# A change to a kernel

A Trainium2 kernel in raw Bass. Each change is traced through the code before it is run; then its result is given, and at the end why.

## The inputs

From the reference program:

~~~python
D_MODEL = 1024
BATCH = 1
SEQ = 256
DEPTH = 2
BRANCH_WIDTH = 512
N_BRANCHES = 3
SWA_Q_HEADS = 8
SWA_KV_HEADS = 2
SWA_GROUP = SWA_Q_HEADS // SWA_KV_HEADS
SWA_HEAD_DIM = BRANCH_WIDTH // SWA_Q_HEADS
WINDOW = 128
N_BUCKETS = 32
MAX_DISTANCE = 128
CONV_CHANNELS = BRANCH_WIDTH
CONV_WIDTH = 31
MLA_HEADS = 8
MLA_Q_RANK = 256
MLA_KV_RANK = 128
MLA_NOPE_DIM = 64
MLA_ROPE_DIM = 32
MLA_V_DIM = BRANCH_WIDTH // MLA_HEADS
ROPE_THETA = 10000.0
Q_BLOCK = 128
D_FF = 4 * D_MODEL
EPS = 1e-6
NEG_INF = -1e30
IN_SPLIT_SIZES = (
    SWA_Q_HEADS * SWA_HEAD_DIM,
    SWA_KV_HEADS * SWA_HEAD_DIM,
    SWA_KV_HEADS * SWA_HEAD_DIM,
    2 * CONV_CHANNELS,
    MLA_Q_RANK,
    MLA_KV_RANK,
    MLA_ROPE_DIM,
    N_BRANCHES * D_MODEL,
)
IN_COLS = sum(IN_SPLIT_SIZES)
IN_SPLIT_POINTS = tuple(sum(IN_SPLIT_SIZES[: i + 1]) for i in range(len(IN_SPLIT_SIZES) - 1))
DEPTH_2 = 1
GRID_W = 64
CTX_LEN = 256
H_RET = 4
RET_DK = 128
RET_DV = 128
RET_W = H_RET * RET_DV
def setup_inputs(seed=0):
    out = dict(first_inputs(seed))
    for name, value in second_inputs(seed + 1).items():
        if name != "x":
            out[name + "_2"] = value
    return out
def setup_inputs(seed=0):
    import zlib
    import numpy as np
    out = dict(_drawn_inputs(seed))
    spreads = {}
    factors = {'swa_sinks': 5.902,
     'g_q_norm': 4.025,
     'g_kv_norm': 3.303,
     'b_conv_ln': 3.579,
     'norm_mix_post_2': 4.203,
     'norm_ffn_post_2': 6.246,
     'gdn_a_log_2': 2.812,
     'ret_gn_w_2': 4.008,
     'gdn_norm_w_2': 4.677}
    for name, (base, spread) in spreads.items():
        noise = np.random.default_rng([zlib.crc32(name.encode()), seed]).standard_normal(out[name].shape)
        drawn = base * np.exp(spread * noise) if base else spread * noise
        out[name] = jnp.asarray(drawn.astype(out[name].dtype))
    for name, factor in factors.items():
        out[name] = (out[name] * factor).astype(out[name].dtype)
    return out
~~~

## The kernel

This version passes the check below. Parts that the changes do not touch are left out, as marked.

~~~python
from contextlib import ExitStack
import numpy as np
import concourse.bass as bass
import concourse.mybir as mybir
ALU = mybir.AluOpType
ACT = mybir.ActivationFunctionType
AX = mybir.AxisListType
F32 = mybir.dt.float32
I32 = mybir.dt.int32
F32R = mybir.dt.float32r
P = 128
D = 1024
T = 256
KT = D // P
LAYERS = 2
# ... lines 16 to 22 left out
CHUNK = 4096
SLOTS = 4
# ... lines 25 to 92 left out
def tables():
# ... lines 94 to 114 left out
    for n in range(7):
        b = 1 << n
        pair = (i[:, None] // (2 * b)) == (i[None, :] // (2 * b))
# ... lines 118 to 127 left out
    put("cos2", np.cos(ang).astype(np.float32).reshape(2, P, 64).transpose(1, 0, 2).reshape(P, 128))
    put("sin2", np.sin(ang).astype(np.float32).reshape(2, P, 64).transpose(1, 0, 2).reshape(P, 128))
# ... lines 130 to 138 stand in the diff
def at(l, per_layer, n):
    return l * per_layer + n
def build(nc, stream, experts, params_once, params_layer, consts, positions, ctx_t, x_t, small, wt_rows, out):
    with ExitStack() as ctx:
        def sb(name, shape, dt=F32):
            return ctx.enter_context(nc.sbuf_tensor(name, shape, dt))
        def sem(name):
            return ctx.enter_context(nc.semaphore(name))
# ... lines 147 to 150 left out
        def placed(name, at_, dims, dt=F32R):
            return nc.alloc_sbuf_tensor_at(name, [P, *dims], dt, offset=mem_at + 4 * at_)
# ... lines 153 to 159 left out
        def carve(at_, *dims):
            n = int(np.prod(dims))
            v = arena[:, at_:at_ + n]
            if len(dims) == 1:
                return v
# ... lines 165 to 171 stand in the diff
        ckvT = carve(10240, 2, T)
        csq = carve(24568, 3, T)
# ... lines 174 to 176 left out
        yT = carve(15872, 12, T)
# ... lines 178 to 185 left out
        hx = carve(26112, KT, T)
        sq_in = carve(26112, KT, T)
        ARENA_AT = SLOTS * CHUNK
        slot_raw = [placed(f"slot_{n}", CHUNK * n, [CHUNK], F32) for n in range(SLOTS)]
        slot_lo = [placed(f"slot_{n}_rest", CHUNK * n, [CHUNK]) for n in range(SLOTS)]
        w_hi = placed("weights_rounded", ARENA_AT + 16384, [3, CHUNK // 2])
        hm_hi = placed("h_mlp_rounded", ARENA_AT + 26112, [KT, T])
        hm_lo = placed("h_mlp_rest", ARENA_AT + 23552, [KT, T])
        ff_hi = placed("ff_rounded", ARENA_AT, [FF_TILES, T])
# ... lines 195 to 200 stand in the diff
        bias = sb("bias", [P, HEADS, 384])
        rope_at = -(-nc.sbuf_base // 32) * 32
# ... lines 203 to 229 left out
        landed = [sem(f"chunk_landed_{s}") for s in range(SLOTS)]
        used = [sem(f"chunk_used_{s}") for s in range(SLOTS)]
        full = [sem(f"bank_full_{b}") for b in range(2)]
        free = [sem(f"bank_free_{b}") for b in range(2)]
# ... lines 234 to 244 left out
        s_bs = sem("bias_rows_stored")
# ... lines 246 to 249 left out
        s_h = sem("h_ready")
# ... lines 251 to 255 left out
        s_rot = sem("rotary_done")
# ... lines 257 to 263 left out
        s_pv = sem("heads_done")
        s_y = sem("y_copied")
# ... lines 266 to 268 left out
        s_yc = sem("y_conv_ready")
        s_mg = sem("merged_ready")
        s_st = sem("sums_of_squares_full")
        s_hd = sem("hidden_ready")
        s_hh = sem("hidden_rounded")
# ... lines 274 to 279 stand in the diff
            def __init__(self, eng, s):
# ... lines 281 to 288 left out
        def bank_of(name):
            return PAIR_AT[name] % 2
        def pair(name):
            return ps[:, bank_of(name), :].rearrange("p (h t) -> p h t", h=2)
        def wait_free(eng, name, l):
            eng.wait_ge(free[bank_of(name)], at(l, BANK_PAIRS, PAIR_AT[name] // 2 + 1))
        def wait_read(eng, name, l):
            eng.wait_ge(free[bank_of(name)], at(l, BANK_PAIRS, PAIR_AT[name] // 2 + 2))
        def wait_full(eng, name, l):
            eng.wait_ge(full[bank_of(name)], at(l, BANK_PAIRS, PAIR_AT[name] // 2 + 1))
        def wait_chunk(pe, l, c):
            pe.wait_ge(landed[c % SLOTS], at(l, 16 * LAYER_CHUNKS // SLOTS, 16 * (c // SLOTS + 1)))
# ... lines 301 to 305 left out
        ORDER = [LAYER_AT + c for c in range(LAYERS * LAYER_CHUNKS)]
# ... lines 307 to 311 left out
        far = carve(10752, 2 * C // 8, 2 * C)
# ... lines 313 to 319 stand in the diff
                pe.wait_ge(s_reach, 2 if i < 2 else 3)
                m = near if i < 2 else far
                m = m.rearrange("p q k -> p (q k)")
                for j in range(QG):
                    o = (QG * (i if i < 2 else i - 2) + j) * 512
                    mm = nc.tensor.matmul(ps[N_BUCKETS * j:N_BUCKETS * (j + 1), 2 + i, :], bias_w[:, :], m[:, o:o + 512], start=True, stop=True)
                mm.then_inc(s_bf, 1)
        def copy_bias_tile(act, i):
            act.wait_ge(s_bf, i + 1)
            nc.scalar.copy(bias_tile(i), ps[:, 2 + i, :]).then_inc(s_bc, 1)
        def store_bias(sp):
            sp.wait_ge(s_bc, 6)
            rows = bias_rows.rearrange("(q g) h k -> q (g h) k", g=QG)
            for j in range(QG):
                for i in range(6):
                    src = bias_tile(i)[N_BUCKETS * j:N_BUCKETS * (j + 1), :]
                    if i < 2:
                        q0 = 4 * (QG * i + j)
                        dst = rows[q0:q0 + 4, :, 0:128].rearrange("q g k -> g q k")
                        sp.dma_start(dst, src.rearrange("p (q k) -> p q k", q=4)).then_inc(s_bs, 16)
                    else:
                        q0 = 2 * (QG * (i - 2) + j)
                        dst = rows[q0:q0 + 2, :, 128:384].rearrange("q g k -> g q k")
                        sp.dma_start(dst, src.rearrange("p (q k) -> p q k", q=2)).then_inc(s_bs, 16)
        def load_bias(sp):
            sp.wait_ge(s_bs, 16 * 6 * QG)
# ... lines 346 to 560 left out
        def second_tensor(pe):
# ... lines 562 to 564 left out
            def mul(o, lhs, rhs, start, stop, **kw):
                mm = nc.tensor.matmul(o, lhs, rhs, start=start, stop=stop, **kw)
                if pend and start and not stop:
                    mm.then_inc(used[pend.pop()], 1)
                return mm
            def take():
                c = chunk_at[0]
                chunk_at[0] += 1
                pe.wait_ge(landed[c % SLOTS], 16 * (c // SLOTS + 1))
                return slot_raw[c % SLOTS][:, :]
            def spent():
                assert not pend
                pend.append((chunk_at[0] - 1) % SLOTS)
            def done(mm, name):
                mm.then_inc(full2[b2(name)], 1)
# ... lines 580 to 991 left out
        def second_scalar(act):
# ... lines 993 to 1193 left out
            for i in range(4):
                got(act, f"wo{i}")
                A(sq_post[:, 2 * i:2 * i + 2, :], bank2(f"wo{i}", 2), ACT.Square, scale=0.5).then_inc(E_("squares"), 1)
# ... lines 1197 to 1209 left out
        def experts_scalar(act, link):
            A = nc.scalar.activation
            act.wait_ge(E_("tables_full"), 1)
            A(rw[:, 0, :, :], ps[:, 2, 0:P].rearrange("p (t e) -> p t e", t=2), ACT.Exp, scale=-1.0).then_inc(E_("router_exp"), 1)
            for i in range(4):
                act.wait_ge(E_("turned"), i + 1)
                nc.scalar.copy(h2_hi[i // 2][:, 512 * (i % 2):512 * (i % 2) + 512], ps[:, 4 + i, :]).then_inc(E_("h2_rounded"), 1)
# ... lines 1217 to 1221 left out
            def copy_hidden(dst, bank, n):
                act.wait_ge(E_("hidden_turned"), n)
                nc.scalar.copy(dst, ps[:, bank, 0:256].rearrange("p (k s) -> p k s", k=2)).then_inc(E_("hidden_copied"), 1)
            for t in range(2):
                copy_hidden(hidT[:, t, :, :], t, t + 1)
            def copy_gathered(g, i):
                act.wait_ge(E_("gathered"), 4 * g + i + 1)
                nc.scalar.copy(xg[g % 2][:, 2 * i:2 * i + 2, :], ps[:, 1, :].rearrange("p (k s) -> p k s", k=2)).then_inc(E_("gathered_copied"), 1)
            for i in range(4):
                copy_gathered(0, i)
            for i in range(UNITS):
# ... lines 1233 to 1241 left out
                for half in range(2):
# ... lines 1243 to 1245 left out
                    nc.scalar.copy(y_hi[:, 512 * half:512 * half + 512], ps[:, 2 + half, :]).then_inc(E_("y_by_scalar"), 1)
# ... lines 1247 to 1255 left out
            for half in range(2):
                A(y_norm[:, 0, 512 * half:512 * half + 512], ps[:, 4 + half, :], ACT.Identity, scale=y_scale[:, 0:1]).then_inc(E_("y_by_scalar"), 1)
# ... lines 1258 to 1260 left out
        def sync_tail(sp):
            for s in range(SLOTS):
                sp.wait_ge(used[s], NCHUNK // SLOTS + 1)
# ... lines 1264 to 1293 left out
        def second_vector(dve):
            link = Step(dve, E_("vector_step_2"))
            tt, ts, stt = nc.vector.tensor_tensor, nc.vector.tensor_scalar, nc.vector.scalar_tensor_tensor
# ... lines 1297 to 1423 left out
            for n, (q, s, d) in enumerate(RET_STEPS):
# ... lines 1425 to 1435 left out
                dst = r_prev[d][d if q == 0 else 1 - d]
# ... lines 1437 to 1670 left out
            for i in range(4):
                dve.wait_ge(E_("h2_rounded"), i + 1)
                o = slice(512 * (i % 2), 512 * (i % 2) + 512)
                tt(h2_lo[i // 2][:, o], ps[:, 4 + i, :], h2_hi[i // 2][:, o].bitcast(F32), ALU.subtract).then_inc(E_("h2_rest"), 1)
# ... lines 1675 to 1707 left out
            def hidden(dst, src, bank, weight, n):
                dve.wait_ge(E_("silu_done"), n)
                if weight is None:
                    tt(dst, src, ps[:, bank, 256:512], ALU.mult).then_inc(E_("expert_hidden_ready"), 1)
                else:
                    stt(dst, src, weight, ps[:, bank, 256:512], ALU.mult, ALU.mult).then_inc(E_("expert_hidden_ready"), 1)
# ... lines 1714 to 1778 left out
            for i in range(UNITS):
# ... lines 1780 to 1786 left out
                for half in range(2):
                    dve.wait_ge(E_("y_by_scalar"), 2 * i + half + 1)
                    o = slice(512 * half, 512 * half + 512)
                    tt(y_lo[:, o], ps[:, 2 + half, :], y_hi[:, o].bitcast(F32), ALU.subtract).then_inc(E_("y_by_vector"), 1)
# ... lines 1791 to 1805 left out
        def _(sp):
# ... lines 1807 to 1811 left out
            for i, chunk in enumerate(ORDER):
                sp.wait_ge(used[i % SLOTS], i // SLOTS + 1)
                sp.dma_start(slot_raw[i % SLOTS][:, :], stream[chunk]).then_inc(landed[i % SLOTS], 16)
# ... lines 1815 to 1817 left out
                    load_bias(sp)
# ... lines 1819 to 1824 stand in the diff
            ones_m = ones[:, :]
            for s_ in (*used, *free):
                pe.sem_inc(s_, 1)
            pending = []
            def mul(o, lhs, rhs, start, stop):
                mm = nc.tensor.matmul(o, lhs, rhs, start=start, stop=stop)
                if pending and start and not stop:
                    mm.then_inc(used[pending.pop()], 1)
                return mm
            def spent(chunk):
                assert not pending
                pending.append(chunk % SLOTS)
            pe.wait_ge(s_ones, 1)
            for l in range(LAYERS):
                def tiles(name, chunk, offset, lhs_cols, rhs, nk, half, rows=slice(0, P)):
                    for k in range(nk):
                        o = offset + k * lhs_cols
                        mm = mul(pair(name)[rows, half, :], slot_raw[chunk % SLOTS][:, o:o + lhs_cols], rhs(k), k == 0, k == nk - 1)
                    return mm
                def done(mm, name, chunk=None):
                    mm.then_inc(full[bank_of(name)], 1)
# ... lines 1846 to 1857 left out
                for i in range(2):
                    wait_free(pe, f"q{i}", l)
                    for j in range(2):
                        mm = tiles(f"q{i}", 0, (2 * i + j) * 1024, P, gained, KT, j)
                    done(mm, f"q{i}")
# ... lines 1863 to 1869 stand in the diff
                for t in range(2):
                    for k in range(KT):
                        mm = nc.tensor.matmul(pair("kv")[:, 1, t * P:(t + 1) * P], hx[:, k, t * P:(t + 1) * P],
                                              slot_raw[1][:, 1024 + k * P:1024 + (k + 1) * P], start=(k == 0), stop=(k == KT - 1))
                done(mm, "kv")
                wait_free(pe, "cq", l)
                tiles("cq", 1, 2048, P, h, KT, 0)
# ... lines 1877 to 1915 left out
                def scores(n):
# ... lines 1917 to 1925 left out
                    if n == 8:
                        pe.wait_ge(s_rot, at(l, 1, 1))
# ... lines 1928 to 1940 left out
                def weigh(n):
                    hd = n % HEADS
                    pe.wait_ge(s_pt, at(l, 16, n + 1))
                    if n >= 4 and n % 2 == 0:
                        pe.wait_ge(s_y, at(l, 8, n // 2 - 1))
# ... lines 1946 to 1949 left out
                    nc.tensor.matmul(y[:, 0:P], v(0), pT[:, n % 2, 0:P], start=True, stop=True)
# ... lines 1951 to 2022 stand in the diff
                    else:
                        nc.tensor.matmul(o, hi, x_hi, start=start, stop=False)
                    mm = nc.tensor.matmul(o, hi, x_lo, start=False, stop=False)
                    if first and n:
                        mm.then_inc(s_wu, 1)
                    return nc.tensor.matmul(o, lo, x_hi, start=False, stop=stop)
                for i in range(16):
# ... lines 2030 to 2032 left out
                    wait_free(pe, f"up{i}", l)
# ... lines 2034 to 2040 stand in the diff
                    done(mm, f"up{i}")
                    if i % 2 == 1:
                        spent(c)
                    if i == 1:
                        pe.wait_ge(s_sq, at(l, 9, 9))
                        for k in range(KT):
                            mm = mul(ps[:, SUM_BANK, 0:T], ones_m, sq_mlp[:, k, :], k == 0, k == KT - 1)
# ... lines 2048 to 2066 left out
        def gate_conv_var(act, l):
# ... lines 2068 to 2072 left out
            mm.then_inc(s_yc, 1)
        @block.scalar
        def _(act):
            link = Step(act, a_chain)
            for l in range(LAYERS):
# ... lines 2078 to 2089 left out
                if l == 0:
                    act.wait_ge(s_load, 16 * 4)
                    nc.scalar.activation(csil[:, :, 0], vec[:, VP["c"]:VP["c"] + 8], ACT.Exp, scale=-1.0)
                    nc.scalar.activation(csil[:, :, 1], vec[:, VP["c_ctx"]:VP["c_ctx"] + 8], ACT.Exp, scale=-1.0).then_inc(s_sil, 1)
                wait_full(act, "kv", l)
                nc.scalar.copy(kv[:, :, :], pair("kv")).then_inc(free[bank_of("kv")], 1)
# ... lines 2096 to 2099 left out
                nc.scalar.activation(csq[:, 0:2, :], pair("cq"), ACT.Square).then_inc(s_cq, 1)
                nc.scalar.copy(cqT[:, :, :], pair("cq")).then_inc(free[bank_of("cq")], 1)
                wait_full(act, "ckv", l)
                nc.scalar.activation(csq[:, 2, :], pair("ckv")[:, 0, :], ACT.Square).then_inc(s_cq, 1)
                nc.scalar.copy(ckvT[:, 0, :], pair("ckv")[:, 0, :])
                link(nc.scalar.copy(ckvT[64:96, 1, :], pair("ckv")[64:96, 1, :]))
                act.sem_inc(free[bank_of("ckv")], 1)
# ... lines 2107 to 2110 left out
                for i in range(4):
# ... lines 2112 to 2117 left out
                    nc.scalar.activation(tanh_g[:, i % 2, :], pair(f"u{i}")[:, 1, :], ACT.Tanh, scale=0.5).then_inc(s_tg, 1)
                if l == 0:
                    act.wait_ge(s_ang, 1)
# ... lines 2121 to 2126 stand in the diff
                    act.sem_inc(free[bank_of(f"qup{i}")], 1)
                    act.sem_inc(s_up, 1)
                for i in range(4):
                    wait_full(act, f"kup{i}", l)
                    link(nc.scalar.copy(kcat[0:64, 2 * i:2 * i + 2, :], pair(f"kup{i}")[0:64]))
                    act.sem_inc(free[bank_of(f"kup{i}")], 1)
                    act.sem_inc(s_up, 1)
                for t in range(2):
                    wait_full(act, f"vup{t}", l)
# ... lines 2136 to 2150 stand in the diff
                        mm = nc.scalar.activation(probs[:, n % 3, a:e], probs[:, n % 3, a:e], ACT.Exp,
                                                  bias=nmax[:, n % 3, t:t + 1], accum_out=esum[:, n % 3, t:t + 1])
# ... lines 2153 to 2155 left out
                def copy_turned(n):
                    act.wait_ge(s_tf, at(l, 16, n + 1))
                    if n >= 2:
                        act.wait_ge(s_pv, at(l, 16, n - 1))
                    nc.scalar.copy(pT[:, n % 2, :], ps[:, T_BANK + n % 2, 0:384]).then_inc(s_pt, 1)
                def copy_y(m):
# ... lines 2162 to 2195 stand in the diff
                for i in range(16):
                    wait_full(act, f"up{i}", l)
                    if i >= 2:
                        act.wait_ge(s_hd, at(l, 16, i - 1))
                    nc.scalar.activation(relu[:, i % 2, :], ps[:, bank_of(f"up{i}"), :], ACT.Relu).then_inc(free[bank_of(f"up{i}")], 1)
                    wait_read(act, f"up{i}", l)
                    nc.scalar.activation(ff_hi[:, 2 * i:2 * i + 2, :], relu[:, i % 2, :].rearrange("p (h t) -> p h t", h=2), ACT.Square).then_inc(s_hh, 1)
# ... lines 2203 to 2208 left out
        def _(dve):
            link = Step(dve, v_chain)
            tt, ts, stt = nc.vector.tensor_tensor, nc.vector.tensor_scalar, nc.vector.scalar_tensor_tensor
# ... lines 2212 to 2218 left out
            def bias_masks():
# ... lines 2220 to 2237 left out
                tt(bias_w[:, :].rearrange("p (g h) -> p g h", g=QG), own[:, :].rearrange("p (o h) -> p o h", o=1).broadcast_to([P, QG, HEADS]),
                   group[:, :].rearrange("p (g o) -> p g o", o=1).broadcast_to([P, QG, HEADS]), ALU.mult).then_inc(s_reach, 1)
# ... lines 2240 to 2272 left out
            for l in range(LAYERS):
# ... lines 2274 to 2279 left out
                def q_scaled(i):
                    wait_full(dve, f"q{i}", l)
                    tt(qT[:, 2 * i:2 * i + 2, :], pair(f"q{i}"), over_tokens(2), ALU.mult).then_inc(free[bank_of(f"q{i}")], 1)
# ... lines 2283 to 2288 left out
                z.then_inc(s_h, 1)
# ... lines 2290 to 2295 left out
                def glu(i):
                    dve.wait_ge(s_tg, at(l, 4, i + 1))
                    stt(upad[:, i, CONV_W - 1:], tanh_g[:, i % 2, :], 1.0, pair(f"u{i}")[:, 0, :], ALU.add, ALU.mult).then_inc(free[bank_of(f"u{i}")], 1)
# ... lines 2299 to 2302 left out
                ts(stat[:, 0, :], pair("c_norm")[:, 0, :], 1.0 / 256, EPS, ALU.mult, ALU.add)
                link(ts(stat[:, 1, :], pair("c_norm")[:, 1, :], 1.0 / 128, EPS, ALU.mult, ALU.add))
                dve.sem_inc(free[bank_of("c_norm")], 1)
                nc.vector.reciprocal(stat[:, :, :], stat[:, :, :]).then_inc(s_var, 1)
                dve.wait_ge(s_std, at(l, 3, 2))
                for k in range(2):
                    stt(cqT[:, k, :], cqT[:, k, :], L_(l, "g_q", k), stat[:, 0, :], ALU.mult, ALU.mult)
# ... lines 2310 to 2315 stand in the diff
                def wide(a, n):
                    return a.rearrange("p (o t) -> p o t", o=1).broadcast_to([32, n, T])
# ... lines 2318 to 2332 left out
                dve.sem_inc(s_rot, 1)
                taps = [(k, w) for w in range(CONV_W) for k in range(4)]
                tap_at = [0]
                def conv_steps(n):
                    for k, w in taps[tap_at[0]:tap_at[0] + n]:
                        u = upad[:, k, w:w + T]
                        tap = half_w[:, k * CONV_W + w:k * CONV_W + w + 1]
                        if w == 0:
                            z = ts(conv[:, k, :], u, tap, L_(l, "b_dw", k), ALU.mult, ALU.add)
                        else:
                            z = stt(conv[:, k, :], u, tap, conv[:, k, :], ALU.mult, ALU.add)
                        if k == 3:
                            link(z)
                        tap_at[0] += 1
                def soften(n):
# ... lines 2348 to 2355 left out
                    scale = 64 ** -0.5 if n < 8 else 96 ** -0.5
# ... lines 2357 to 2366 left out
                def normalise(n):
# ... lines 2368 to 2372 left out
                    for t, (a, e) in enumerate(SEG):
                        z = ts(probs[:, n % 3, a:e], probs[:, n % 3, a:e], esum[:, n % 3, t:t + 1], None, ALU.mult)
                    z.then_inc(s_pn, 1)
# ... lines 2376 to 2392 stand in the diff
                nc.vector.reciprocal(stat[:, 0, :], stat[:, 0, :]).then_inc(s_var, 1)
                dve.wait_ge(s_std, at(l, 3, 3))
# ... lines 2395 to 2433 stand in the diff
                    rest_half(i + 3)
# ... lines 2435 to 2437 left out
                for n in range(19, 34):
# ... lines 2439 to 2441 left out
                    if n in (21, 25, 29, 33):
                        wait_full(dve, f"down{i}", l)
                        xs = xT[:, 2 * i:2 * i + 2, :]
                        y = relu[:, i % 2, :].rearrange("p (h t) -> p h t", h=2)
                        tt(y, pair(f"down{i}"), over_tokens(2), ALU.mult).then_inc(free[bank_of(f"down{i}")], 1)
                        wait_read(dve, f"down{i}", l)
                        tt(xs, xs, y, ALU.add).then_inc(s_end, 1)
# ... lines 2449 to 2466 left out
def _features(w, first, count, width=P):
    return [_tiles(w, np.arange(first + i * width, first + (i + 1) * width)) for i in range(count)]
def _layer_stream(w_in, w_q_up, w_kv_up, w_branch, w_out, w_up, w_down):
    r = np.arange
    parts = [_tiles(w_in, np.concatenate([r(64 * j, 64 * j + 64), r(64 * (j + 4), 64 * (j + 4) + 64)])) for j in range(4)]
    parts += _features(w_in, 512, 1) + _features(w_in, 640, 1) + _features(w_in, 1792, 2)
    c2 = _features(w_in, 2048, 1) + [_tiles(w_in, r(2176, 2208))]
    c2 += [_tiles(w_q_up, r(96 * h, 96 * h + 96)) for h in range(8)]
    c2 += [_tiles(w_kv_up, r(128 * h, 128 * h + 64)) for h in range(8)]
    c2 += [_tiles(w_kv_up, np.concatenate([r(128 * h + 64, 128 * h + 128) for h in range(8)]))]
# ... lines 2477 to 2485 stand in the diff
    r = np.arange
    S = 2064
    parts = [_tiles(w_in, r(0, 512)), _tiles(w_in, r(512, 1024))]
    parts += _features(w_in, 1024, 8)
    rest = [_tiles(w_in, r(S, S + 512))]
    rest += _features(w_in, S + 1024, 4) + _features(w_in, S + 512, 4) + _features(w_in, S + 1536, 4)
# ... lines 2492 to 2498 left out
def arrays_of(i):
# ... lines 2500 to 2507 left out
    gate = np.concatenate([a["w_gate_2"][0], a["w_sh_gate_2"]])
# ... lines 2509 to 2552 left out
~~~

## The check

Each version is built for the chip and then run in the instruction-level simulator with its race detector on. The run must end, and the outputs must be finite and agree with the reference within bounds. A version can fail by a data race, a semaphore race, a deadlock, NaN or inf, wrong values, a read of memory that it has not written, or a refusal by the build. The simulator fills memory that was never written with NaN and refuses most reads of bytes that still belong to an earlier tile.

## Change 1, to the kernel above

~~~diff
--- before.py
+++ after.py
@@ -130,9 +130,15 @@
     return t
 PAIRS = (["q0", "q1", "kv", "cq", "ckv"] + ["u0", "u1", "c_norm", "u2", "u3"]
          + [f"qup{i}" for i in range(4)] + [f"kup{i}" for i in range(4)] + ["vup0", "vup1"]
-         + [f"gate{i}" for i in range(12)][:10] + ["conv_mean", "gate10", "conv_var", "gate11"]
-         + [f"branch{i}" for i in range(12)] + [f"out{i}" for i in range(4)]
+         + [f"gate{i}" for i in range(10)] + [f"branch{i}" for i in range(4)]
+         + ["gate10", "conv_mean", "gate11", "conv_var"] + [f"branch{i}" for i in range(4, 12)] + [f"out{i}" for i in range(4)]
          + [f"up{i}" for i in range(16)] + [f"down{i}" for i in range(4)])
+UNIT = 1024
+GATE_UNITS = [*range(20), *range(24, 28)]
+UNITS_IN_LAYER = 44
+VECTOR_UNITS = [u for u in range(UNITS_IN_LAYER) if u not in GATE_UNITS]
+ROUNDED = 28
+RESTS = 13
 PAIR_AT = {name: n for n, name in enumerate(PAIRS)}
 assert len(PAIRS) % 2 == 0
 BANK_PAIRS = len(PAIRS) // 2
@@ -165,7 +171,7 @@
             names = "abc"[:len(dims)]
             return v.rearrange(f"p ({' '.join(names)}) -> p {' '.join(names)}", **dict(zip(names, dims)))
         gates = carve(0, 24, T)
-        merged = carve(6144, KT, T)
+        merged = carve(0, KT, T)
         qT = carve(8192, 4, T)
         kv = carve(9216, 2, T)
         cqT = carve(9728, 2, T)
@@ -195,6 +201,23 @@
         ff_lo = placed("ff_rest", ARENA_AT + 8192, [FF_TILES, T])
         sq_mlp = carve(14336, KT, T)
         SUM_BANK = 6
+        hx_hi = placed("h_rounded", ARENA_AT + 6144, [KT, T])
+        hx_lo = placed("h_rest", ARENA_AT + 26112, [KT, T])
+        yb_hi = placed("y_branch_rounded", ARENA_AT + 10752, [12, T])
+        yb_lo = placed("y_branch_rest", ARENA_AT + 15872, [12, T])
+        merged_hi = placed("merged_rounded", ARENA_AT + 13824, [KT, T])
+        merged_lo = placed("merged_rest", ARENA_AT, [KT, T])
+        unit_at = [16896, 23552, 24576, 22528, 10752, 11776, 12800]
+        unit_hi = [placed(f"unit_rounded_{n}", ARENA_AT + a, [UNIT]) for n, a in enumerate(unit_at)]
+        def rounded_home(u):
+            if u >= 36:
+                return unit_hi[4 + u % 3]
+            return unit_hi[3 if u >= 20 and u % 3 == 0 else u % 3]
+        def unit_home(tiles, u):
+            a = (u % 4) * UNIT
+            return tiles[(5 + u // 4) % SLOTS][:, a:a + UNIT]
+        def y_tile(b):
+            return 4 * (0, 2, 1)[b]
         def x_gained(l):
             return carve(23552 if l else 6144, KT, T)
         bias_at = -(-nc.sbuf_base // 32) * 32
@@ -274,6 +297,7 @@
         s_wh = sem("weights_rounded_ready")
         s_wl = sem("weights_rest_ready")
         s_wu = sem("weights_half_used")
+        s_ul = sem("unit_rest_by_gpsimd")
         s_end = sem("x_ready")
         s_out = sem("out_stored")
         class Step:
@@ -313,7 +337,7 @@
         bias_rows = nc.dram_tensor("bias_rows", (C, HEADS, 384), F32, kind="Internal").ap()
         QG = P // N_BUCKETS
         def bias_tile(i):
-            return carve(6144 + 512 * i, 512) if i < 4 else carve(20088 + 512 * (i - 4), 512)
+            return carve(512 * i, 512) if i < 4 else carve(20088 + 512 * (i - 4), 512)
         def bias_tiles(pe):
             pe.wait_ge(s_reach, 1)
             for i in range(6):
@@ -1819,6 +1843,10 @@
             sync_tail(sp)
         @block.gpsimd
         def _(pool):
+            for l in range(LAYERS):
+                for g, u in enumerate(GATE_UNITS):
+                    pool.wait_ge(s_wh, at(l, UNITS_IN_LAYER + 32, u + 1))
+                    nc.gpsimd.tensor_tensor(unit_home(slot_lo, u), unit_home(slot_raw, u), rounded_home(u)[:, :].bitcast(F32), ALU.subtract).then_inc(s_ul, 1)
             spare_loads(pool)
         @block.tensor
         def _(pe):
@@ -1863,7 +1891,7 @@
                     if l and i == 0:
                         sums_in()
                 spent(0)
-                pe.wait_ge(s_h, at(l, 5, 1))
+                pe.wait_ge(s_h, at(l, RESTS, 1))
                 wait_chunk(pe, l, 1)
                 wait_free(pe, "kv", l)
                 tiles("kv", 1, 0, P, h, KT, 0)
@@ -1951,72 +1979,80 @@
                     nc.tensor.matmul(y[:, P:T], v(0), pT[:, n % 2, P:2 * P], start=True, stop=False)
                     mm = nc.tensor.matmul(y[:, P:T], v(1), pT[:, n % 2, 2 * P:3 * P], start=False, stop=True)
                     mm.then_inc(s_pv, 1)
-                half_at = [0]
-                def gate_half():
-                    g = half_at[0]
-                    half_at[0] += 1
-                    if g >= 24:
-                        return
-                    name, c = f"gate{g // 2}", 5 + g // 4
-                    if g % 4 == 0:
-                        wait_chunk(pe, l, c)
+                def unit(u, parts):
+                    if u in GATE_UNITS:
+                        pe.wait_ge(s_ul, at(l, len(GATE_UNITS), GATE_UNITS.index(u) + 1))
+                    else:
+                        pe.wait_ge(s_wl, at(l, len(VECTOR_UNITS) + 32, VECTOR_UNITS.index(u) + 1))
+                    hi, lo = rounded_home(u), unit_home(slot_lo, u)
+                    m = 0
+                    for dst, count, xs in parts:
+                        for k in range(count):
+                            x_hi, x_lo = xs(k)
+                            w = slice(m * P, (m + 1) * P)
+                            mul(dst, hi[:, w], x_hi, k == 0, False)
+                            mm = nc.tensor.matmul(dst, hi[:, w], x_lo, start=False, stop=False)
+                            if m == 0 and u:
+                                mm.then_inc(s_wu, 1)
+                            mm = nc.tensor.matmul(dst, lo[:, w], x_hi, start=False, stop=k == count - 1)
+                            m += 1
+                    if u % 4 == 3:
+                        spent(5 + u // 4)
+                    return mm
+                def gate_unit(g):
+                    u = GATE_UNITS[g]
+                    name = f"gate{g // 2}"
+                    if g == 0:
+                        pe.wait_ge(s_h, at(l, RESTS, 2))
                     if g % 2 == 0:
                         wait_free(pe, name, l)
-                    mm = tiles(name, c, (g % 4) * 1024, P, h, KT, g % 2)
+                    mm = unit(u, [(pair(name)[:, g % 2, :], KT, lambda k: (hx_hi[:, k, :], hx_lo[:, k, :]))])
                     if g % 2 == 1:
                         done(mm, name)
-                    if g % 4 == 3:
-                        spent(c)
+                def branch_units(b):
+                    pe.wait_ge(s_h, at(l, RESTS, 3 + b))
+                    for i in range(4 * b, 4 * b + 4):
+                        name = f"branch{i}"
+                        wait_free(pe, name, l)
+                        y = lambda k: (yb_hi[:, 4 * b + k, :], yb_lo[:, y_tile(b) + k, :])
+                        u = (20, 28, 32)[b] + i % 4
+                        done(unit(u, [(pair(name)[:, j, :], 4, y) for j in range(2)]), name)
                 for i in range(19):
                     if i < 16:
                         scores(i)
-                    gate_half()
+                    gate_unit(i)
                     if 2 <= i < 18:
                         turn(i - 2)
                     if i >= 3:
                         weigh(i - 3)
-                gate_half()
+                gate_unit(19)
+                branch_units(0)
+                gate_unit(20)
+                gate_unit(21)
                 pe.wait_ge(s_cv, at(l, 1, 1))
                 wait_free(pe, "conv_mean", l)
                 for k in range(4):
                     mm = mul(pair("conv_mean")[:, 0, :], ones_m, conv[:, k, :], k == 0, k == 3)
                 done(mm, "conv_mean")
-                gate_half()
-                gate_half()
+                gate_unit(22)
+                gate_unit(23)
                 pe.wait_ge(s_cc, at(l, 1, 1))
                 wait_free(pe, "conv_var", l)
                 for k in range(4):
                     mm = mul(pair("conv_var")[:, 0, :], ones_m, upad[:, k, 0:T], k == 0, k == 3)
                 done(mm, "conv_var")
-                gate_half()
-                gate_half()
-                for b in range(3):
-                    n = (0, 2, 1)[b]
-                    if b == 0:
-                        pe.wait_ge(s_y, at(l, 8, 8))
-                    if b == 2:
-                        pe.wait_ge(s_yc, at(l, 1, 1))
-                    wait_chunk(pe, l, 11 + b)
-                    for i in range(4):
-                        name = f"branch{4 * b + i}"
-                        wait_free(pe, name, l)
-                        for j in range(2):
-                            mm = tiles(name, 11 + b, (2 * i + j) * 512, P, lambda k: yT[:, 4 * n + k, :], 4, j)
-                        done(mm, name)
-                    spent(11 + b)
-                pe.wait_ge(s_mg, at(l, 1, 1))
+                branch_units(1)
+                branch_units(2)
+                def merged_parts(k):
+                    pe.wait_ge(s_h, at(l, RESTS, 6 + k // 2))
+                    return merged_hi[:, k, :], merged_lo[:, k, :]
                 for i in range(4):
-                    c = 14 + i // 2
-                    if i % 2 == 0:
-                        wait_chunk(pe, l, c)
                     wait_free(pe, f"out{i}", l)
                     for j in range(2):
-                        mm = tiles(f"out{i}", c, (i % 2 * 2 + j) * 1024, P, lambda k: merged[:, k, :], KT, j)
+                        mm = unit(36 + 2 * i + j, [(pair(f"out{i}")[:, j, :], KT, merged_parts)])
                     done(mm, f"out{i}")
-                    if i % 2 == 1:
-                        spent(c)
                 def three(o, n, k, lo, x_hi, x_lo, start, stop, first):
-                    pe.wait_ge(s_wl, at(l, 32, n + 1))
+                    pe.wait_ge(s_wl, at(l, len(VECTOR_UNITS) + 32, len(VECTOR_UNITS) + n + 1))
                     hi = w_hi[:, n % 3, k * P:(k + 1) * P]
                     if first:
                         mul(o, hi, x_hi, start, False)
@@ -2034,7 +2070,7 @@
                     for j in range(2):
                         for k in range(KT):
                             if i == 0 and j == 0:
-                                pe.wait_ge(s_h, at(l, 5, 2 + k // 2))
+                                pe.wait_ge(s_h, at(l, RESTS, 10 + k // 2))
                             o = (i % 2 * 2 + j) * 1024 + k * P
                             mm = three(pair(f"up{i}")[:, j, :], i, j * KT + k, slot_lo[c % SLOTS][:, o:o + P], hm_hi[:, k, :], hm_lo[:, k, :],
                                        k == 0, k == KT - 1, j == 0 and k == 0)
@@ -2121,6 +2157,8 @@
                     nc.scalar.activation(rope_cs[64:96, 0, :], turns[64:96, 0, :], ACT.Sin)
                     nc.scalar.activation(rope_cs[64:96, 1, :], turns[64:96, 1, :], ACT.Sin,
                                          scale=cst[64:96, CP["rope_sign"]:CP["rope_sign"] + 1]).then_inc(s_sin, 1)
+                act.wait_ge(s_h, at(l, RESTS, 1))
+                nc.scalar.copy(hx_hi[:, :, :], hx[:, :, :]).then_inc(s_hh, 1)
                 for i in range(4):
                     wait_full(act, f"qup{i}", l)
                     link(nc.scalar.copy(qcat[0:96, 2 * i:2 * i + 2, :], pair(f"qup{i}")[0:96]))
@@ -2136,15 +2174,22 @@
                     link(nc.scalar.copy(vm[:, t, :], ps[:, bank_of(f"vup{t}"), :]))
                     act.sem_inc(free[bank_of(f"vup{t}")], 1)
                     act.sem_inc(s_up, 1)
-                gate_at = [0]
-                def gate_tanh():
-                    g = gate_at[0]
-                    gate_at[0] += 1
+                def gate_tanh(g):
+                    if l == 0 and g == 0:
+                        act.wait_ge(s_bs, 16 * 6 * QG)
                     wait_full(act, f"gate{g}", l)
-                    if g == 11:
-                        nc.scalar.activation(gates[:, 2 * g:2 * g + 2, :], pair(f"gate{g}"), ACT.Tanh, scale=0.5).then_inc(free[bank_of(f"gate{g}")], 1)
-                    else:
-                        nc.scalar.activation(gates[:, 2 * g:2 * g + 2, :], pair(f"gate{g}"), ACT.Tanh, scale=0.5).then_inc(free[bank_of(f"gate{g}")], 1)
+                    nc.scalar.activation(gates[:, 2 * g:2 * g + 2, :], pair(f"gate{g}"), ACT.Tanh, scale=0.5).then_inc(free[bank_of(f"gate{g}")], 1)
+                def round_unit(u):
+                    wait_chunk(act, l, 5 + u // 4)
+                    if u >= 3:
+                        act.wait_ge(s_wu, at(l, UNITS_IN_LAYER - 1 + 31, u - 2))
+                    nc.scalar.copy(rounded_home(u)[:, :], unit_home(slot_raw, u)).then_inc(s_wh, 1)
+                def round_y(b):
+                    n = y_tile(b)
+                    nc.scalar.copy(yb_hi[:, 4 * b:4 * b + 4, :], yT[:, n:n + 4, :]).then_inc(s_hh, 1)
+                def round_merged(i):
+                    act.wait_ge(s_mg, at(l, 4, i + 1))
+                    nc.scalar.copy(merged_hi[:, 2 * i:2 * i + 2, :], merged[:, 2 * i:2 * i + 2, :]).then_inc(s_hh, 1)
                 def exps(n):
                     act.wait_ge(s_nm, at(l, 16, n + 1))
                     for t, (a, e) in enumerate(SEG):
@@ -2162,34 +2207,66 @@
                     act.wait_ge(s_pv, at(l, 16, 2 * m + 2))
                     y = m if m < 4 else 4 + m
                     nc.scalar.copy(yT[:, y, :], ps[:, Y_BANK + m % 2, 0:T]).then_inc(s_y, 1)
+                round_unit(0)
+                act.wait_ge(s_rot, at(l, 1, 1))
+                round_unit(1)
                 for i in range(19):
                     if i < 16:
                         exps(i)
                     if i % 2 == 1:
-                        gate_tanh()
+                        gate_tanh(i // 2)
                     if 2 <= i < 18:
                         copy_turned(i - 2)
                     if i >= 4 and i % 2 == 0:
                         copy_y((i - 4) // 2)
-                gate_tanh()
+                    round_unit(i + 2)
+                    if i == 16:
+                        act.wait_ge(s_y, at(l, 8, 4))
+                        act.wait_ge(s_pv, at(l, 16, 14))
+                        round_y(0)
+                round_unit(21)
+                gate_tanh(9)
+                round_unit(22)
+                act.wait_ge(s_y, at(l, 8, 8))
+                round_y(1)
+                for u in range(23, 28):
+                    round_unit(u)
+                gate_tanh(10)
+                round_unit(28)
                 gate_conv(act, l)
-                gate_tanh()
+                round_unit(29)
+                gate_tanh(11)
                 gate_conv_var(act, l)
-                gate_tanh()
+                round_unit(30)
+                act.wait_ge(s_yc, at(l, 1, 1))
+                round_y(2)
+                for u in range(31, 36):
+                    round_unit(u)
+                round_merged(0)
+                round_unit(36)
+                round_merged(1)
+                round_unit(37)
+                round_merged(2)
+                round_merged(3)
+                round_unit(38)
+                round_unit(39)
                 def round_half(n):
                     c = 16 + n // 2
                     wait_chunk(act, l, c)
                     if n >= 3:
-                        act.wait_ge(s_wu, at(l, 31, n - 2))
+                        act.wait_ge(s_wu, at(l, UNITS_IN_LAYER - 1 + 31, UNITS_IN_LAYER - 1 + n - 2))
                     nc.scalar.copy(w_hi[:, n % 3, :], slot_raw[c % SLOTS][:, (n % 2) * 2048:(n % 2) * 2048 + 2048]).then_inc(s_wh, 1)
-                act.wait_ge(s_mg, at(l, 1, 1))
-                for n in range(3):
-                    round_half(n)
                 for i in range(4):
+                    if i < 2:
+                        round_unit(40 + 2 * i)
                     wait_read(act, f"out{i}", l)
                     for k in (2 * i, 2 * i + 1):
                         z = nc.scalar.activation(hm_hi[:, k, :], xT[:, k, :], ACT.Identity, scale=L_(l, "g_mlp", k))
                     z.then_inc(s_hh, 1)
+                    if i < 3:
+                        round_half(i)
+                    if i < 2:
+                        round_unit(41 + 2 * i)
                 nc.scalar.activation(sq_mlp[:, :, :], xT[:, :, :], ACT.Square).then_inc(s_sq, 1)
                 if l == LAYERS - 1:
                     act.dma_start(ctxT, ctx_t).then_inc(E_("loads2"), 16)
@@ -2310,6 +2387,8 @@
                 stt(ckvT[:, 0, :], ckvT[:, 0, :], L_(l, "g_kv", 0), stat[:, 1, :], ALU.mult, ALU.mult).then_inc(s_cn, 1)
                 glu(2)
                 glu(3)
+                dve.wait_ge(s_hh, at(l, ROUNDED, 1))
+                tt(hx_lo[:, :, :], hx[:, :, :], hx_hi[:, :, :].bitcast(F32), ALU.subtract).then_inc(s_h, 1)
                 swap = [(i + 16) % 32 for i in range(32)]
                 cos, sin = rope_cs[64:96, 0, :], rope_cs[64:96, 1, :]
                 dve.wait_ge(s_sin, 1)
@@ -2376,17 +2455,62 @@
                 for i in range(17):
                     if i < 16:
                         soften(i)
-                    conv_steps(8)
+                    conv_steps(6)
                     if i >= 1:
                         normalise(i - 1)
+                def rest_unit(u):
+                    dve.wait_ge(s_wh, at(l, UNITS_IN_LAYER + 32, u + 1))
+                    tt(unit_home(slot_lo, u), unit_home(slot_raw, u), rounded_home(u)[:, :].bitcast(F32), ALU.subtract).then_inc(s_wl, 1)
+                def rest_y(b):
+                    n = y_tile(b)
+                    dve.wait_ge(s_hh, at(l, ROUNDED, 2 + b))
+                    tt(yb_lo[:, n:n + 4, :], yT[:, n:n + 4, :], yb_hi[:, 4 * b:4 * b + 4, :].bitcast(F32), ALU.subtract).then_inc(s_h, 1)
+                def rest_half(n):
+                    c = 16 + n // 2
+                    dve.wait_ge(s_wh, at(l, UNITS_IN_LAYER + 32, UNITS_IN_LAYER + n + 1))
+                    o = slice((n % 2) * 2048, (n % 2) * 2048 + 2048)
+                    tt(slot_lo[c % SLOTS][:, o], slot_raw[c % SLOTS][:, o], w_hi[:, n % 3, :].bitcast(F32), ALU.subtract).then_inc(s_wl, 1)
+                def gated(i):
+                    b, n = i // 4, i % 4
+                    name = f"branch{i}"
+                    wait_full(dve, name, l)
+                    if n == 0:
+                        wait_read(dve, f"gate{(3, 7, 11)[b]}", l)
+                    g = gates[:, 2 * i:2 * i + 2, :]
+                    stt(g, g, 1.0, pair(name), ALU.add, ALU.mult).then_inc(free[bank_of(name)], 1)
+                    if b:
+                        m = merged[:, 2 * n:2 * n + 2, :]
+                        wait_read(dve, name, l)
+                        z = tt(m, m, g, ALU.add)
+                        if b == 2:
+                            z.then_inc(s_mg, 1)
+                def rest_merged(i):
+                    o = slice(2 * i, 2 * i + 2)
+                    dve.wait_ge(s_hh, at(l, ROUNDED, 5 + i))
+                    tt(merged_lo[:, o, :], merged[:, o, :], merged_hi[:, o, :].bitcast(F32), ALU.subtract).then_inc(s_h, 1)
+                rest_unit(20)
+                rest_y(0)
+                rest_unit(21)
+                conv_steps(8)
+                rest_unit(22)
+                gated(0)
+                rest_unit(23)
+                conv_steps(4)
+                gated(1)
+                conv_steps(4)
+                gated(2)
                 conv_steps(len(taps))
                 dve.sem_inc(s_cv, 1)
+                gated(3)
+                rest_y(1)
+                rest_unit(28)
                 wait_full(dve, "conv_mean", l)
                 link(ts(stat[:, 0, :], pair("conv_mean")[:, 0, :], 1.0 / 512, None, ALU.mult))
                 dve.sem_inc(free[bank_of("conv_mean")], 1)
                 for k in range(4):
                     z = tt(conv[:, k, :], conv[:, k, :], stat[:, 0, :], ALU.subtract)
                 z.then_inc(s_cl, 1)
+                rest_unit(29)
                 wait_full(dve, "conv_var", l)
                 link(ts(stat[:, 0, :], pair("conv_var")[:, 0, :], 1.0 / 512, EPS, ALU.mult, ALU.add))
                 dve.sem_inc(free[bank_of("conv_var")], 1)
@@ -2395,39 +2519,47 @@
                 for k in range(4):
                     z = tt(conv[:, k, :], conv[:, k, :], stat[:, 0, :], ALU.mult)
                 z.then_inc(s_cl, 1)
-                for b in range(3):
-                    n = (0, 2, 1)[b]
-                    for i in range(4):
-                        name = f"branch{4 * b + i}"
-                        wait_full(dve, name, l)
-                        if b == 0 and i == 0:
-                            wait_read(dve, "gate11", l)
-                        g = gates[:, 8 * n + 2 * i:8 * n + 2 * i + 2, :]
-                        if b == 0:
-                            stt(merged[:, 2 * i:2 * i + 2, :], g, 1.0, pair(name), ALU.add, ALU.mult).then_inc(free[bank_of(name)], 1)
-                        else:
-                            stt(g, g, 1.0, pair(name), ALU.add, ALU.mult).then_inc(free[bank_of(name)], 1)
-                            wait_read(dve, name, l)
-                            z = tt(merged[:, 2 * i:2 * i + 2, :], merged[:, 2 * i:2 * i + 2, :], g, ALU.add)
-                z.then_inc(s_mg, 1)
-                def rest_half(n):
-                    c = 16 + n // 2
-                    dve.wait_ge(s_wh, at(l, 32, n + 1))
-                    o = slice((n % 2) * 2048, (n % 2) * 2048 + 2048)
-                    tt(slot_lo[c % SLOTS][:, o], slot_raw[c % SLOTS][:, o], w_hi[:, n % 3, :].bitcast(F32), ALU.subtract).then_inc(s_wl, 1)
+                rest_unit(30)
+                gated(4)
+                rest_unit(31)
+                gated(5)
+                rest_y(2)
+                rest_unit(32)
+                gated(6)
+                rest_unit(33)
+                gated(7)
+                rest_unit(34)
+                rest_unit(35)
+                gated(8)
+                rest_merged(0)
+                rest_unit(36)
+                gated(9)
+                rest_merged(1)
+                gated(10)
+                rest_unit(37)
+                rest_merged(2)
+                gated(11)
+                rest_merged(3)
+                rest_unit(38)
+                rest_unit(39)
                 for i in range(4):
                     wait_full(dve, f"out{i}", l)
                     xs = xT[:, 2 * i:2 * i + 2, :]
                     stt(xs, pair(f"out{i}"), 0.5, xs, ALU.mult, ALU.add).then_inc(free[bank_of(f"out{i}")], 1)
-                    if i < 3:
-                        rest_half(i)
+                    if i < 2:
+                        rest_unit(40 + 2 * i)
                     wait_read(dve, f"out{i}", l)
-                    dve.wait_ge(s_hh, at(l, 20, i + 1))
+                    dve.wait_ge(s_hh, at(l, ROUNDED, 9 + i))
                     for k in (2 * i, 2 * i + 1):
                         z = stt(hm_lo[:, k, :], xT[:, k, :], L_(l, "g_mlp", k), hm_hi[:, k, :].bitcast(F32), ALU.mult, ALU.subtract)
                     z.then_inc(s_h, 1)
+                    if i < 2:
+                        rest_unit(41 + 2 * i)
+                    if i in (1, 2):
+                        rest_half(i - 1)
+                rest_half(2)
                 for i in range(16):
-                    dve.wait_ge(s_hh, at(l, 20, 4 + i + 1))
+                    dve.wait_ge(s_hh, at(l, ROUNDED, 12 + i + 1))
                     r = relu[:, i % 2, :].rearrange("p (h t) -> p h t", h=2)
                     link(tt(r, r, r, ALU.mult))
                     tt(ff_lo[:, 2 * i:2 * i + 2, :], r, ff_hi[:, 2 * i:2 * i + 2, :].bitcast(F32), ALU.subtract).then_inc(s_hd, 1)
@@ -2477,9 +2609,9 @@
     u = []
     for i in range(4):
         u += _features(w_in, 768 + 128 * i, 1) + _features(w_in, 1280 + 128 * i, 1)
-    rest = _features(w_in, 2208, 24)
-    for n in (0, 2, 1):
-        rest += _features(w_branch[n], 0, 8)
+    g = _features(w_in, 2208, 24)
+    g = g[0:8] + g[16:24] + g[8:16]
+    rest = g[:20] + _features(w_branch[0], 0, 8) + g[20:] + _features(w_branch[2], 0, 8) + _features(w_branch[1], 0, 8)
     rest += _features(w_out, 0, 8) + _features(w_up, 0, 32) + _features(w_down, 0, 8)
     return np.concatenate([_chunks(parts), _chunks(c2), _chunks(u), _chunks(rest)])
 def _mix_stream(w_in, w_ret, w_gdn, w_o):
~~~

### Trace

**Step 1. The hunks, in order.**
- PAIRS reorders the PSUM pairs. New constants are 1024-column units, `GATE_UNITS` (24), `UNITS_IN_LAYER = 44` and `VECTOR_UNITS` (20).
- `merged` moves from 6144 to 0, over the first eight gate tiles.
- New rounded and rest views appear: `hx_hi/lo`, `yb_hi/lo`, `merged_hi/lo`, and seven `unit_hi` homes.
- Semaphore `s_ul` is added. `bias_tile` 0 to 3 move to 0.
- gpsimd subtracts for the gate units, before `spare_loads`.
- PE waits use `RESTS`. Gate, branch and out matmuls become three-product units, and the up products take new `s_wl` and `s_h` thresholds.
- ACT gains `round_unit`, `round_y`, `round_merged` and the `hx_hi` copy, and `round_half` is interleaved.
- DVE gains `rest_unit`, `rest_y`, `rest_merged` and `gated`, and `rest_half` is interleaved.
- The weight stream is reordered to match.

**Step 2. Stream order against unit numbers.** The host gives `g[:20]`, then branch 0, `g[20:]`, branch 2, branch 1, then out. In units that is 0–19, 20–23, 24–27, 28–31, 32–35, 36–43. `u = (20, 28, 32)[b] + i % 4` with `y_tile` 0, 8, 4 agrees, and `5 + u // 4` ends at chunk 15, so up still starts at chunk 16.

**Step 3. PSUM pairs.** Twenty pairs precede the gates. gate0–9 are 20–29, branch0–3 are 30–33, gate10 is 34, conv_mean 35, gate11 36, conv_var 37. PE issues in that order. conv_mean needs branch3 read: DVE does `gated(3)` after `s_cv`, and PE has already passed branch3, so no cycle arises here.

**Step 4. Arena homes.** Does `unit_hi[0]` at 16896–17920 meet live y data? It is yT tiles 4–7, the conv branch, because `copy_y` writes 0–3 and 8–11. Its last unit is 18, since `u >= 20` with `u % 3 == 0` goes to home 3. Homes 4–6 lie on `yb_hi` blocks 0–2. Unit 38 takes block 2, and its wait `s_wu` 36 means unit 36 has begun, so unit 35, the last branch unit, is complete; the Trainium skill's tensor-engine page says MATMULs complete in program order. `hx_hi` at 6144 lies on layer 0's `x_gained`, but ACT has passed `wait_full` on kv, which PE issues after q. `yb_lo` and `hx_lo` are written in place over their own sources by one subtract.

Bias tiles 0 to 3 now lie under gates 0–7. `gate_tanh(0)` waits `s_bs` for all stores in layer 0, which closes that.

**Step 5. Reuse of a unit home.** `s_wu` rises once per unit except unit 0, on that unit's second matmul. `round_unit(u)` waits u − 2. At u = 3 that is 1: unit 1 has begun, unit 0 has finished, and home 0 is free. A layer gives 43 from units plus 31 from halves, which equals the stride `UNITS_IN_LAYER - 1 + 31`.

**Step 6. gpsimd.** Both inputs and the output are in SBUF, which this engine may use. It waits `s_wh` u + 1 for units 0–19 and 24–27. ACT rounds 0, 1, 2–20, 21, 22, 23–27 in order, with nothing else on `s_wh` between, so each threshold names its unit. The body of `spare_loads` is left out.

**Step 7. Do the same thresholds hold at the end of the layer?** The waits are `at(l, UNITS_IN_LAYER + 32, u + 1)` in `rest_unit` and `UNITS_IN_LAYER + n + 1` in `rest_half`. They assume that ACT finishes all 44 units before any half. ACT's order up to unit 39 is ascending, so `s_wh` is 40 there in layer 0. The next loop is:

`if i < 2: round_unit(40 + 2 * i)` … `if i < 3: round_half(i)` / `if i < 2: round_unit(41 + 2 * i)`

By trips:
- i = 0: unit 40 gives 41, half 0 gives 42, unit 41 gives 43.
- i = 1: unit 42 gives 44, half 1 gives 45, unit 43 gives 46.
- i = 2: half 2 gives 47.

DVE's thresholds:
- `rest_unit(40)` waits 41: correct.
- `rest_unit(41)` waits 42: met by half 0, while unit 41 is the 43rd.
- `rest_unit(42)` waits 43: met by unit 41, while unit 42 is the 44th.
- `rest_unit(43)` waits 44: met by unit 42, while unit 43 is the 46th.
- `rest_half(0)` waits 45, `rest_half(1)` 46 and `rest_half(2)` 47, all at or after their own copies.

**Step 8. Does anything else order unit 41?** Its home is `unit_hi[4 + 41 % 3]`, index 6, at 12800, last holding unit 38. DVE's trip i = 0 waits full out0, then `wait_read` on out0, then `s_hh` 9. ACT raises `s_hh` 9 before `round_half(0)`, so none of these follows the unit 41 copy. DVE then waits only `s_wh` 42. ACT's copy of unit 41 comes next on its own queue, after `wait_chunk` 15 and `s_wu` 39.

On the passing of 42, DVE reads home 6 and overwrites `unit_home(slot_lo, 41)` in slot 3. ACT at the same time reads that slot and writes home 6. Neither access is ordered with the other: home 6 is a write against a read, and the slot is a read against an in-place write. The overview page of the Trainium skill says that engines run independently and meet only at semaphores.

PE cannot close it either. PE's unit 41 waits `s_wl` for unit 41, which comes after DVE's subtract, and unit 41's rounding is not waited for by that subtract.

**Step 9. Can the run stop earlier?** ACT in trip 0 waits for out0 to be read. PE needs units 36 and 37, whose rests precede. Chunk 16 uses slot 0, whose chunk 12 ends with unit 31; chunk 17 uses slot 1, ended by unit 35. `round_unit(41)` waits `s_wu` 39, which PE reaches with unit 39 already rested. No cycle shows on this path.

The conv segment also runs on: `round_unit(28)` waits unit 26, that is gate11, which needs gate10 read and conv_mean issued, and both precede. `s_h` per layer is 1 + 1 + 3 + 4 + 4 = 13 and `s_hh` is 1 + 3 + 4 + 4 + 16 = 28, equal to `RESTS` and `ROUNDED`.

**Step 10. Weighing.** The order of the tail is the one fault found: `s_wh` counts half 0 before unit 41 while `rest_unit` counts units first. All the increments come from ACT in order, so it is a wrong threshold that leaves memory accesses unordered. It exists on every schedule in layer 0, before outputs exist. Wrong sums could follow, but the race detector should report first, on `unit_hi[6]` or slot 3 between ACT and DVE. The forecast is a data race.

Verdict before the run: it fails with a data race (chance of passing: 4 in 100).

### Result

The version failed with a data race.

~~~text
RaceCondition: Single-core race (core 0)
READ(unit_rounded_6_75) without proper synchronization with prior op WRITE(unit_rounded_6_75) which is Activation instruction #179, but this READ is only synchronized with Activation instructions through #178.
Prior Instruction I-15450 : ACT TensorCopy wait:S[weights_half_used]>=39 out=[dt.float32r@unit_rounded_6_75_set:[[1024, 128], [1, 1024]]] in=[dt.float32@slot_3_53_set+1024:[[4096, 128], [1, 1024]]]  update:S[weights_rounded_ready]++1
Current Instruction I-18340 : DVE TensorTensor wait:S[weights_rounded_ready]>=42 out=[dt.float32r@slot_3_rest_57_set+1024:[[4096, 128], [1, 1024]]] in=[dt.float32@slot_3_53_set+1024:[[4096, 128], [1, 1024]], dt.float32@unit_rounded_6_75_set:[[1024, 128], [1, 1024]]] op=AluOpType.subtract  update:S[weights_rest_ready]++1
~~~

## Trying a fix

Steps 7 and 8 found it: DVE's `weights_rounded_ready` wait of 42 is met by half 0, so its read of `unit_rounded_6_75` is synchronized only through #178, while unit 41's copy is #179. ACT must round all units before halves; reordering it mends unit 42 and 43 too.

~~~diff
--- before.py
+++ after.py
@@ -2264,8 +2264,8 @@
                         z = nc.scalar.activation(hm_hi[:, k, :], xT[:, k, :], ACT.Identity, scale=L_(l, "g_mlp", k))
                     z.then_inc(s_hh, 1)
-                    if i < 3:
-                        round_half(i)
                     if i < 2:
                         round_unit(41 + 2 * i)
+                    if i >= 1:
+                        round_half(i - 1)
                 nc.scalar.activation(sq_mlp[:, :, :], xT[:, :, :], ACT.Square).then_inc(s_sq, 1)
                 if l == LAYERS - 1:
~~~

Units 40 to 43 now raise `s_wh` to 41 to 44 and halves 0 to 2 raise it to 45 to 47, as DVE waits. The order matches DVE's rests, and totals stay unchanged. `round_unit(43)` needs only unit 41 begun, which trip 0 has rested, so no cycle shows. Halves come later, over dead buffers, `yb_lo` among them. What remains is a fault in layer 1 or in left-out code that the first race hid. Chance of passing: 83 in 100.

The patched version passed the check.

The run confirms that ACT's reordered copies satisfy DVE's waits in the simulator; the patched version was not run on a chip. The patch cures the fault. The cause says "ACT must round all units before halves", but raising the three late `rest_unit` thresholds to 43, 44 and 46 would also name the right copies. The patch gives up the early place of the halves: each now follows the next trip's `wait_read`.

## Why change 1 failed

A wait for a count on `s_wh` covers a copy only if the count is at or above the place of that copy's increment in ACT's order; 42, 43 and 44 lie below the places of units 41, 42 and 43, which are 43, 44 and 46. The code's own counts decide this; the Trainium skill's architecture overview supports it, since engines meet only at semaphores. On a chip, DVE could subtract stale contents of the unit home (not run).

Before the change the printed increments of `s_wh` were those of halves 0 to 2, rounded in ascending order, so `n + 1` named each of these copies; the later halves' copies are in left-out lines.

The trace in hindsight. The forecast was right. Step 7 decided it by running through the tail, and step 8 named the pair of accesses that the message reports. Both hold.

Recounted and holding as well: the pair positions 20 to 37, 43 + 31 for `s_wu`, 13 for `s_h`, 28 for `s_hh`, and the chunk and slot numbers of step 9.

Step 6 left the body of `spare_loads` open and said so. The patched version only reorders ACT's copies and it passed, so the doubts about homes, `s_ul` and cycles are settled for the simulator. No second fault showed.

To carry over. When two kinds of copy share one counting semaphore and the waiters compute thresholds from fixed positions, list the producer's increments in issue order through the interleaved loop and check that each threshold is not below the place of the copy it is meant for. A higher threshold also orders the copy, as `rest_half(0)` and `rest_half(1)` show, but it waits for more and must not close a cycle.
